# Retimed reload of the residual input and the wake-up rule after the DRAM transpose round trip

A Trainium2 kernel in Tile, reviewed for correctness before it was run.

## The reference

~~~python
import math
import jax
import jax.numpy as jnp
from jax import lax
import numpy as np
D_MODEL = 2048
BATCH = 1
SEQ = 256
DEPTH = 2
D_MIX = D_MODEL
N_GROUPS = 4
GROUP_W = D_MIX // N_GROUPS
HEAD_DIM = 128
N_HEADS = GROUP_W // HEAD_DIM
DIFF_QK_DIM = HEAD_DIM // 2
MOBA_BLOCK = 256
MOBA_TOPK = 3
MOBA_Q_CHUNK = 64
GLA_DK = HEAD_DIM // 2
GLA_DV = HEAD_DIM
GLA_RANK = 16
GLA_TAU = 16.0
GLA_CHUNK = 64
Q_BLOCK = 128
ROPE_THETA = 500000.0
ROPE_FRACTION = 4
RMS_EPS = 1e-6
FOX_F_BIAS_CENTER = 3.0
SEGMENTS = (
    ("fox_q", GROUP_W), ("fox_k", GROUP_W), ("fox_v", GROUP_W),
    ("fox_f", N_HEADS), ("fox_g", GROUP_W),
    ("diff_q", GROUP_W), ("diff_k", GROUP_W), ("diff_v", GROUP_W), ("diff_g", GROUP_W),
    ("moba_q", GROUP_W), ("moba_k", GROUP_W), ("moba_v", GROUP_W), ("moba_g", GROUP_W),
    ("gla_q", N_HEADS * GLA_DK), ("gla_k", N_HEADS * GLA_DK), ("gla_v", N_HEADS * GLA_DV),
    ("gla_a", GLA_RANK), ("gla_g", GROUP_W),
)
D_IN = sum(w for _, w in SEGMENTS)
kernel_name = "hymba_fox_diff_moba_gla_block"
def rms_norm(x, g):
    xf = x.astype(jnp.float32)
    y = xf * lax.rsqrt(jnp.mean(xf * xf, axis=-1, keepdims=True) + RMS_EPS)
    return (y * g.astype(jnp.float32)).astype(x.dtype)
def split_columns(proj):
    parts, off = {}, 0
    for name, width in SEGMENTS:
        parts[name] = proj[..., off:off + width]
        off += width
    return parts
def to_heads(t, d):
    b, s, _ = t.shape
    return t.reshape(b, s, -1, d).transpose(0, 2, 1, 3)
def from_heads(t):
    b, h, s, d = t.shape
    return t.transpose(0, 2, 1, 3).reshape(b, s, h * d)
def diff_pair(t):
    b, s, _ = t.shape
    t = t.reshape(b, s, N_HEADS, 2, DIFF_QK_DIM).transpose(3, 0, 2, 1, 4)
    return t[0], t[1]
def query_blocks(t, block):
    b, h, s, d = t.shape
    return t.reshape(b, h, s // block, block, d).transpose(2, 0, 1, 3, 4)
def merge_query_blocks(o):
    n, b, h, blk, d = o.shape
    return o.transpose(1, 2, 0, 3, 4).reshape(b, h, n * blk, d)
def rope_table(seq, rot_dim):
    inv_freq = ROPE_THETA ** (-jnp.arange(0, rot_dim, 2, dtype=jnp.float32) / rot_dim)
    ang = jnp.arange(seq, dtype=jnp.float32)[:, None] * inv_freq[None, :]
    return jnp.cos(ang), jnp.sin(ang)
def partial_rope(t, cos, sin):
    half = cos.shape[-1]
    rot = 2 * half
    t1, t2, rest = t[..., :half], t[..., half:rot], t[..., rot:]
    c = cos.astype(t.dtype)
    s = sin.astype(t.dtype)
    return jnp.concatenate([t1 * c - t2 * s, t1 * s + t2 * c, rest], axis=-1)
def forgetting_attention(q, k, v, log_f):
    b, h, s_len, d = q.shape
    cum = jnp.cumsum(log_f.astype(jnp.float32), axis=-1)
    n_blk = s_len // Q_BLOCK
    cum_blocks = cum.reshape(b, h, n_blk, Q_BLOCK).transpose(2, 0, 1, 3)
    k_pos = jnp.arange(s_len)
    scale = d ** -0.5
    def block(args):
        i, q_i, c_i = args
        logits = jnp.einsum("bhqd,bhkd->bhqk", q_i, k, preferred_element_type=jnp.float32) * scale
        logits = logits + c_i[..., :, None] - cum[:, :, None, :]
        q_pos = i * Q_BLOCK + jnp.arange(Q_BLOCK)
        logits = jnp.where(k_pos[None, :] <= q_pos[:, None], logits, -jnp.inf)
        p = jax.nn.softmax(logits, axis=-1)
        return jnp.einsum("bhqk,bhkd->bhqd", p.astype(v.dtype), v)
    out = lax.map(block, (jnp.arange(n_blk), query_blocks(q, Q_BLOCK), cum_blocks))
    return merge_query_blocks(out)
def differential_attention(q1, q2, k1, k2, v, lam):
    s_len, d = q1.shape[2], q1.shape[3]
    n_blk = s_len // Q_BLOCK
    k_pos = jnp.arange(s_len)
    scale = d ** -0.5
    def block(args):
        i, q1_i, q2_i = args
        q_pos = i * Q_BLOCK + jnp.arange(Q_BLOCK)
        causal = k_pos[None, :] <= q_pos[:, None]
        def probs(q_i, k_full):
            logits = jnp.einsum("bhqd,bhkd->bhqk", q_i, k_full, preferred_element_type=jnp.float32) * scale
            return jax.nn.softmax(jnp.where(causal, logits, -jnp.inf), axis=-1)
        p = probs(q1_i, k1) - lam * probs(q2_i, k2)
        return jnp.einsum("bhqk,bhkd->bhqd", p.astype(v.dtype), v)
    out = lax.map(block, (jnp.arange(n_blk), query_blocks(q1, Q_BLOCK), query_blocks(q2, Q_BLOCK)))
    return merge_query_blocks(out)
def moba_attention(q, k, v):
    b, h, s_len, d = q.shape
    n_blk = -(-s_len // MOBA_BLOCK)
    pad = n_blk * MOBA_BLOCK - s_len
    widths = ((0, 0), (0, 0), (0, pad), (0, 0))
    qp, kp, vp = (jnp.pad(t, widths) for t in (q, k, v))
    k_blocks = kp.reshape(b, h, n_blk, MOBA_BLOCK, d)
    v_blocks = vp.reshape(b, h, n_blk, MOBA_BLOCK, d)
    k_mean = jnp.mean(k_blocks.astype(jnp.float32), axis=3)
    n_sel = min(MOBA_TOPK, n_blk)
    scale = d ** -0.5
    gather = jax.vmap(jax.vmap(lambda blocks, idx: blocks[idx]))
    def chunk(args):
        c, q_c = args
        q_pos = c * MOBA_Q_CHUNK + jnp.arange(MOBA_Q_CHUNK)
        own = (c * MOBA_Q_CHUNK) // MOBA_BLOCK
        gate = jnp.einsum("bhqd,bhnd->bhqn", q_c.astype(jnp.float32), k_mean)
        gate = jnp.where(jnp.arange(n_blk) < own, gate, -jnp.inf)
        _, top_idx = lax.top_k(gate, n_sel)
        sel_ok = jnp.arange(n_sel) < own
        k_sel = gather(k_blocks, top_idx)
        v_sel = gather(v_blocks, top_idx)
        s_sel = jnp.einsum("bhqd,bhqjld->bhqjl", q_c, k_sel, preferred_element_type=jnp.float32) * scale
        s_sel = jnp.where(sel_ok[:, None], s_sel, -jnp.inf).reshape(b, h, MOBA_Q_CHUNK, n_sel * MOBA_BLOCK)
        k_own = lax.dynamic_slice_in_dim(kp, own * MOBA_BLOCK, MOBA_BLOCK, axis=2)
        v_own = lax.dynamic_slice_in_dim(vp, own * MOBA_BLOCK, MOBA_BLOCK, axis=2)
        s_own = jnp.einsum("bhqd,bhld->bhql", q_c, k_own, preferred_element_type=jnp.float32) * scale
        own_pos = own * MOBA_BLOCK + jnp.arange(MOBA_BLOCK)
        s_own = jnp.where(own_pos[None, :] <= q_pos[:, None], s_own, -jnp.inf)
        p = jax.nn.softmax(jnp.concatenate([s_sel, s_own], axis=-1), axis=-1).astype(v.dtype)
        p_sel = p[..., :n_sel * MOBA_BLOCK].reshape(b, h, MOBA_Q_CHUNK, n_sel, MOBA_BLOCK)
        p_own = p[..., n_sel * MOBA_BLOCK:]
        return (jnp.einsum("bhqjl,bhqjld->bhqd", p_sel, v_sel)
                + jnp.einsum("bhql,bhld->bhqd", p_own, v_own))
    n_chunk = (n_blk * MOBA_BLOCK) // MOBA_Q_CHUNK
    out = lax.map(chunk, (jnp.arange(n_chunk), query_blocks(qp, MOBA_Q_CHUNK)))
    return merge_query_blocks(out)[:, :, :s_len]
def gla_chunked(q, k, v, log_a):
    b, h, s_len, dk = q.shape
    dv = v.shape[-1]
    qf = q.astype(jnp.float32) * dk ** -0.5
    kf = k.astype(jnp.float32)
    vf = v.astype(jnp.float32)
    gf = log_a.astype(jnp.float32)
    qc, kc, vc, gc = (query_blocks(t, GLA_CHUNK) for t in (qf, kf, vf, gf))
    causal = jnp.tril(jnp.ones((GLA_CHUNK, GLA_CHUNK), dtype=bool))[..., None]
    def step(state, inp):
        q_i, k_i, v_i, g_i = inp
        cum = jnp.cumsum(g_i, axis=2)
        rel = jnp.where(causal, cum[:, :, :, None, :] - cum[:, :, None, :, :], -jnp.inf)
        scores = jnp.einsum("bhtd,bhsd,bhtsd->bhts", q_i, k_i, jnp.exp(rel))
        o = (jnp.einsum("bhts,bhsv->bhtv", scores, v_i)
             + jnp.einsum("bhtd,bhdv->bhtv", q_i * jnp.exp(cum), state))
        last = cum[:, :, -1:, :]
        state = (jnp.exp(last[:, :, 0, :])[..., None] * state
                 + jnp.einsum("bhsd,bhsv->bhdv", k_i * jnp.exp(last - cum), v_i))
        return state, o
    state0 = jnp.zeros((b, h, dk, dv), jnp.float32)
    _, out = lax.scan(step, state0, (qc, kc, vc, gc))
    return merge_query_blocks(out).astype(v.dtype)
def hybrid_layer(x, layer_idx, norm_g, w_in, fox_fb, diff_lam, diff_norm_g,
                 gla_wa2, gla_ba, gla_norm_g, w_out, rope_diff, rope_moba):
    h = rms_norm(x, norm_g)
    p = split_columns(jnp.einsum("bsd,de->bse", h, w_in))
    log_f = jax.nn.log_sigmoid((p["fox_f"] + fox_fb).astype(jnp.float32)).transpose(0, 2, 1)
    fox = forgetting_attention(to_heads(p["fox_q"], HEAD_DIM), to_heads(p["fox_k"], HEAD_DIM),
                               to_heads(p["fox_v"], HEAD_DIM), log_f)
    fox = from_heads(fox) * jax.nn.silu(p["fox_g"])
    lambda_init = 0.8 - 0.6 * math.exp(-0.3 * layer_idx)
    lf = diff_lam.astype(jnp.float32)
    lam = jnp.exp(jnp.sum(lf[0] * lf[1])) - jnp.exp(jnp.sum(lf[2] * lf[3])) + lambda_init
    q1, q2 = diff_pair(p["diff_q"])
    k1, k2 = diff_pair(p["diff_k"])
    q1, q2, k1, k2 = (partial_rope(t, *rope_diff) for t in (q1, q2, k1, k2))
    diff = differential_attention(q1, q2, k1, k2, to_heads(p["diff_v"], HEAD_DIM), lam)
    diff = rms_norm(diff, diff_norm_g) * (1.0 - lambda_init)
    diff = from_heads(diff) * jax.nn.silu(p["diff_g"])
    mq = partial_rope(to_heads(p["moba_q"], HEAD_DIM), *rope_moba)
    mk = partial_rope(to_heads(p["moba_k"], HEAD_DIM), *rope_moba)
    moba = moba_attention(mq, mk, to_heads(p["moba_v"], HEAD_DIM))
    moba = from_heads(moba) * jax.nn.silu(p["moba_g"])
    a_logit = jnp.einsum("bsr,re->bse", p["gla_a"], gla_wa2) + gla_ba
    log_a = jax.nn.log_sigmoid(a_logit.astype(jnp.float32)) / GLA_TAU
    gla = gla_chunked(to_heads(p["gla_q"], GLA_DK), to_heads(p["gla_k"], GLA_DK),
                      to_heads(p["gla_v"], GLA_DV), to_heads(log_a, GLA_DK))
    gla = from_heads(rms_norm(gla, gla_norm_g)) * jax.nn.silu(p["gla_g"])
    mixed = jnp.concatenate([fox, diff, moba, gla], axis=-1)
    return x + jnp.einsum("bse,ed->bsd", mixed, w_out)
def setup_inputs(seed: int = 0) -> dict:
    key = jax.random.key(seed)
    ks = jax.random.split(key, 11)
    f32 = jnp.float32
    nrm = jax.random.normal
    x = nrm(ks[0], (BATCH, SEQ, D_MODEL), f32)
    norm_g = 1.0 + 0.02 * nrm(ks[1], (DEPTH, D_MODEL), f32)
    w_in = nrm(ks[2], (DEPTH, D_MODEL, D_IN), f32) * D_MODEL ** -0.5
    fox_fb = FOX_F_BIAS_CENTER + 0.1 * nrm(ks[3], (DEPTH, N_HEADS), f32)
    diff_lam = 0.1 * nrm(ks[4], (DEPTH, 4, DIFF_QK_DIM), f32)
    diff_norm_g = 1.0 + 0.02 * nrm(ks[5], (DEPTH, HEAD_DIM), f32)
    gla_wa2 = nrm(ks[6], (DEPTH, GLA_RANK, N_HEADS * GLA_DK), f32) * GLA_RANK ** -0.5
    gla_ba = 0.1 * nrm(ks[7], (DEPTH, N_HEADS * GLA_DK), f32)
    gla_norm_g = 1.0 + 0.02 * nrm(ks[8], (DEPTH, GLA_DV), f32)
    w_out = nrm(ks[9], (DEPTH, D_MIX, D_MODEL), f32) * D_MIX ** -0.5
    final_norm_g = 1.0 + 0.02 * nrm(ks[10], (D_MODEL,), f32)
    return {"x": x, "norm_g": norm_g, "w_in": w_in, "fox_fb": fox_fb, "diff_lam": diff_lam,
            "diff_norm_g": diff_norm_g, "gla_wa2": gla_wa2, "gla_ba": gla_ba,
            "gla_norm_g": gla_norm_g, "w_out": w_out, "final_norm_g": final_norm_g}
def reference(x, norm_g, w_in, fox_fb, diff_lam, diff_norm_g, gla_wa2, gla_ba,
              gla_norm_g, w_out, final_norm_g):
    s_len = x.shape[1]
    rope_diff = rope_table(s_len, DIFF_QK_DIM // ROPE_FRACTION)
    rope_moba = rope_table(s_len, HEAD_DIM // ROPE_FRACTION)
    for l in range(DEPTH):
        x = hybrid_layer(x, l, norm_g[l], w_in[l], fox_fb[l], diff_lam[l], diff_norm_g[l],
                         gla_wa2[l], gla_ba[l], gla_norm_g[l], w_out[l], rope_diff, rope_moba)
    return rms_norm(x, final_norm_g)
_drawn_inputs = setup_inputs
def setup_inputs(seed=0):
    import zlib
    import numpy as np
    out = dict(_drawn_inputs(seed))
    spreads = {}
    factors = {'fox_fb': 54.248,
     'diff_norm_g': 8.0,
     'gla_ba': 3.264,
     'gla_norm_g': 7.087,
     'final_norm_g': 8.205}
    for name, (base, spread) in spreads.items():
        noise = np.random.default_rng([zlib.crc32(name.encode()), seed]).standard_normal(out[name].shape)
        drawn = base * np.exp(spread * noise) if base else spread * noise
        out[name] = jnp.asarray(drawn.astype(out[name].dtype))
    for name, factor in factors.items():
        out[name] = (out[name] * factor).astype(out[name].dtype)
    return out
~~~

## The kernel before

This version passed the check below.

Parts that the change does not touch are left out, as marked.

~~~python
import math
from collections import deque
from contextlib import ExitStack
from functools import partial
import ml_dtypes
import numpy as np
import concourse.bass as bass
import concourse.tile as tile
from concourse import mybir
from concourse._compat import with_exitstack
F32 = mybir.dt.float32
F32R = mybir.dt.float32r
BF16 = mybir.dt.bfloat16
U8 = mybir.dt.uint8
AF = mybir.ActivationFunctionType
OP = mybir.AluOpType
AX = mybir.AxisListType
P = 128
SEQ = 256
D = 2048
DEPTH = 2
KT = D // P
H = 4
HD = 128
GW = 512
EPS = 1e-6
GLA_LEVELS = (64, 32, 16, 8, 4, 2, 1)
NL = len(GLA_LEVELS)
GLA_TAU = 16.0
NEG = -1.0e30
RAW_BUFS = 5
PART_BUFS = 4
WARM = (512,) * 7 + (256,)
HALVED = 3
X_AFTER = (4, 10, 16, 22)
MIDDLE = ("gla_v", "fox_q", "fox_k", "fox_v", "fox_g", "diff_q", "diff_k", "moba_q", "moba_k", "diff_g", "moba_g", "moba_v", "diff_v")
NAMES = ("moba_v", "diff_v")
PAIR = tuple(3 + MIDDLE.index(z) for z in NAMES)
FORMS_AT = {i: (3, 6, 8) for i in range(3, 12)}
FORMS_AT[12] = (3,)
FORM_ORDER = ("p2", "p5", "p3", "p1", "p6", "p7", "p4")
BY_DMA = True
SUM_OF = {"p5": 3, "p3": 0, "p6": 1, "p7": 2}
PLAIN_OF = {"p1": (0, 0), "p2": (8, 0), "p4": (8, 1)}
T4 = 14
KEPT = 2
PATIENCE = 0
AHEAD = 3.0
STALL = 0.3
LEAD = 1.5
HANDOVER = 0.2
SOON = 0.5
LANDED = 1.5
SAFE = 1.0
ROOM = 2.0
BEFORE_LO = 1.5
BEFORE_HI = 1.5
WRITE = 5.0
READ = 7.5
FACTORS = (1.0, -1.0, 0.125)
ORDER = (3, 0, 1, 2)
GROUPS = {"fox": 0, "dif": 1, "mob": 2, "gla": 3}
STEP_W = 1024
PART_W = 1088
DIFF_HALF = 8
MOBA_HALF = 16
SEGMENTS = (
    ("fox_q", 512), ("fox_k", 512), ("fox_v", 512), ("fox_f", 4), ("fox_g", 512),
    ("diff_q", 512), ("diff_k", 512), ("diff_v", 512), ("diff_g", 512),
    ("moba_q", 512), ("moba_k", 512), ("moba_v", 512), ("moba_g", 512),
    ("gla_q", 256), ("gla_k", 256), ("gla_v", 512), ("gla_a", 16), ("gla_g", 512),
)
COL = {}
_off = 0
for _n, _w in SEGMENTS:
    COL[_n] = _off
    _off += _w
D_IN = _off
TYPES = {"f": np.float32, "b": ml_dtypes.bfloat16}
def _constants():
    i = np.arange(P)
    tables, at = {"f": [], "b": []}, {}
    def put(name, a, kind="f"):
        parts = tables[kind]
        at[name] = (sum(x.shape[1] for x in parts), a.shape[1])
        parts.append(np.ascontiguousarray(a, TYPES[kind]))
    put("ident", np.eye(P))
    put("after", (i[:, None] > i[None, :]))
    put("upto", -1.0 * (i[:, None] <= i[None, :]))
    put("heads", np.stack([i < 64, i >= 64], 1))
    put("neg", np.where(i[None, :] > i[:, None], NEG, 0.0), "b")
    masks = []
    for h in GLA_LEVELS:
        blk, second = i // (2 * h), (i // h) % 2 == 1
        masks.append(((blk[:, None] == blk[None, :]) & ~second[:, None])[:, second])
    put("masks", np.concatenate(masks, 1), "b")
    for name, half in (("rope_d", DIFF_HALF), ("rope_m", MOBA_HALF)):
        rot = 2 * half
        inv = np.float32(500000.0) ** (-np.arange(0, rot, 2, dtype=np.float32) / np.float32(rot))
        ang = np.arange(SEQ, dtype=np.float32)[None, :] * inv[:, None]
        cs = np.concatenate([np.cos(ang), np.cos(ang), -np.sin(ang), np.sin(ang)], 0)
        put(name, cs.reshape(2 * rot, 2, P).transpose(2, 1, 0).reshape(P, -1))
    return {k: np.concatenate(v, 1) for k, v in tables.items()}, at
CONST, CAT = _constants()
def _blocks():
    def whole(name):
        return [(COL[name], 512)]
    def block(w, l, cols, kind="rows", groups=(0, 1, 2, 3)):
        kts = [g * 4 + i for g in groups for i in range(4)]
        n = sum(z for _, z in cols)
        return {"w": w, "l": l, "cols": cols, "n": n, "kind": kind, "kts": kts, "per": 4 if n * 4 <= STEP_W else 2}
    out = []
    for l in range(DEPTH):
        for cols in (
            [(COL["gla_a"], 348)],
            [(COL["gla_q"], 512)],
            [(COL["gla_g"] + 332, 180), (COL["fox_f"], 4), (COL["fox_v"], 164)],
            *([(COL["fox_v"] + 164, 348)] if name == "fox_v" else whole(name) for name in MIDDLE),
        ):
            out.append(block("w_in", l, cols))
        for chunk in range(4):
            cut = l + 1 == DEPTH and chunk == 3
            out.append(block("w_out", l, [(chunk * 512, 256 if cut else 512)], "rows", (3, 0, 1, 2)))
    out.append(block("w_out", DEPTH - 1, [(D - 256, 256)], "apart", (3, 0, 1, 2)))
    return out
_BLOCKS = _blocks()
LAYER = 20
FIRST = tuple(l * LAYER + i for l in range(DEPTH) for i in range(3))
def _pair_steps(l):
    raws = {"p1": ("11",), "p3": ("22",), "p7": ("11",), "p2": ("21",)}
    if not BY_DMA:
        raws.update({"p6": ("22",), "p4": ("21",)})
    return [{"pair": l, "form": f, "c": c, "from": [(q, c) for q in raws.get(f, ())], "first": c == 0, "last": c == 3}
            for f in FORM_ORDER for c in range(4)]
def _steps():
    steps = []
    for i, b in enumerate(_BLOCKS):
        if b["w"] == "w_in" and i % LAYER in PAIR:
            continue
        per = b["per"]
        for j in range(0, KT, per):
            key = (i // LAYER * LAYER, j // 4, j if i < 3 and j < 4 else 4, i) if i in FIRST else (i, 0, 0, i)
            if b["w"] == "w_out" and b["cols"][0][0] < 1536:
                chunk = b["cols"][0][0] // 512
                later = j // 4
                key = (i - chunk, later if j >= 8 else 1, 0, i)
            steps.append((key, len(steps), {"block": i, "kts": b["kts"][j:j + per], "first": j == 0, "last": j + per == KT}))
    steps = [s for _, _, s in sorted(steps, key=lambda z: z[:2])]
    for l in range(DEPTH):
        rest = deque(_pair_steps(l))
        for i, places in FORMS_AT.items():
            own = [k for k, s in enumerate(steps) if s.get("block") == l * LAYER + i]
            for z, at in enumerate(places):
                steps.insert(own[0] + at + z, rest.popleft())
        assert not rest
    at, where = 0, {}
    def place(key, size):
        nonlocal at
        if key not in where:
            where[key] = at
            at += size
        return where[key]
    for s in steps:
        if "pair" in s:
            s["at"] = {q: place((s["pair"], q), P * 1024) for q in s["from"] + [("12", s["c"])] * (s["form"] == FORM_ORDER[0])}
        else:
            s["at"] = place(len(where), P * len(s["kts"]) * _BLOCKS[s["block"]]["n"])
    return steps, where
def pair_part(q, c):
    kts = [(8 if q[0] == "2" else 0) + c * 2 + i for i in range(2)]
    return kts, COL[NAMES[int(q[1]) - 1]]
def in_steps(w_in, w_out):
    w, (steps, where) = {"w_in": w_in, "w_out": w_out}, _steps()
    flat = np.empty(sum(a.size for a in w.values()), np.float32)
    def keep(at, for_kt):
        a = np.stack(for_kt, 1).reshape(-1)
        flat[at:at + a.size] = a
    for s in steps:
        if "pair" in s:
            continue
        b = _BLOCKS[s["block"]]
        keep(s["at"], [np.concatenate([w[b["w"]][b["l"], k * P:(k + 1) * P, c:c + n] for c, n in b["cols"]], 1) for k in s["kts"]])
    for key, at in where.items():
        if isinstance(key, tuple):
            l, (kts, col) = key[0], pair_part(*key[1])
            keep(at, [w_in[l, k * P:(k + 1) * P, col:col + 512] for k in kts])
    return flat
def bcast_rows(ap1d, offset, n):
    return bass.AP(tensor=ap1d.tensor, offset=ap1d.offset + offset, ap=[[0, P], [1, n]])
class Times:
    def __init__(self):
        self.now, self.latest, self.ends = 0.0, 0.0, {}
    def name(self, a):
        return getattr(getattr(a, "tensor", a), "name", None)
    def of(self, *operands):
        return max((self.ends.get(self.name(a), 0.0) for a in operands if hasattr(a, "shape")), default=0.0)
    def end(self, out, at):
        self.ends[self.name(out)] = at
        self.latest = max(self.latest, at)
class Timed:
    def __init__(self, eng, times, fixed, per):
        self.eng, self.times, self.fixed, self.per, self.tail = eng, times, fixed, per, 0.0
    def __getattr__(self, name):
        f = getattr(self.eng, name)
        def call(*args, **kw):
            operands = [a for a in (*args, *kw.values()) if hasattr(a, "shape")]
            n = max(int(np.prod(a.shape[1:])) for a in operands)
            start = max(self.tail, self.times.now, self.times.of(*operands[1:]))
            self.tail = start + self.fixed + self.per * n
            for a in (args[0], kw.get("accum_out")):
                if a is not None:
                    self.times.end(a, self.tail + HANDOVER)
            return f(*args, **kw)
        return call
    def move(self, out, src, us, **kw):
        self.times.end(out, max(self.times.now, self.times.of(src)) + us)
        self.eng.dma_start(out, src, **kw)
class Slots:
    def __init__(self, pool, name, n, **kw):
        self.pool, self.name, self.kw = pool, name, kw
        self.free = deque(range(n))
        self.held = {}
        self.younger = None
    def get(self, shape, dt=F32):
        i = self.free.popleft()
        t = self.pool.tile(shape, dt, name=f"{self.name}{i}", tag=f"{self.name}{i}", bufs=1)
        self.held[id(t)] = (i, t)
        return t
    def take(self, shape, dt=F32):
        while not self.free or (self.younger and len(self.free) <= KEPT * self.younger()):
            yield
        return self.get(shape, dt)
    def put(self, *tiles):
        for t in tiles:
            self.free.append(self.held.pop(id(t))[0])
class Halves:
    def __init__(self, slots):
        self.slots, self.held, self.spare = slots, {}, deque()
    @property
    def free(self):
        return self.spare or self.slots.free
    def get(self, shape, dt=F32):
        if not self.spare:
            four = self.slots.get([P, 1024])
            self.spare.extend((four, i) for i in range(2))
        four, i = self.spare.popleft()
        t = four[:, i * 512:i * 512 + int(np.prod(shape[1:]))]
        if len(shape) > 2:
            names = "abcd"[:len(shape) - 1]
            t = t.rearrange(f"p ({' '.join(names)}) -> p {' '.join(names)}", **dict(zip(names, shape[1:])))
        self.held[id(t)] = (four, i, t)
        return t
    def take(self, shape, dt=F32):
        while not self.spare and (not self.slots.free or len(self.slots.free) <= KEPT * self.slots.younger()):
            yield
        return self.get(shape, dt)
    def put(self, *tiles):
        for t in tiles:
            four, i, _ = self.held.pop(id(t))
            other = [z for z in self.spare if z[0] is four]
            if other:
                self.spare.remove(other[0])
                self.slots.put(four)
            else:
                self.spare.append((four, i))
@with_exitstack
def hybrid_trunk(
    ctx: ExitStack,
    tc: tile.TileContext,
    x: bass.AP,
    xt: bass.AP,
    norm_gt: bass.AP,
    weights: bass.AP,
    fox_fb: bass.AP,
    diff_lam: bass.AP,
    diff_norm_gt: bass.AP,
    gla_wa2: bass.AP,
    gla_ba: bass.AP,
    gla_norm_gt: bass.AP,
    final_norm_g: bass.AP,
    const: bass.AP,
    const_b: bass.AP,
    out: bass.AP,
):
    nc = tc.nc
    times = Times()
    v_ = Timed(nc.vector, times, 0.07, 1.043e-3)
    a_ = Timed(nc.scalar, times, 0.16, 0.84e-3)
    g_ = Timed(nc.gpsimd, times, 2.0, 1e-3)
    q_ = Timed(nc.sync, times, 0.0, 0.0)
    t_ = nc.tensor
    cp = ctx.enter_context(tc.tile_pool(name="cp", bufs=1))
    big = ctx.enter_context(tc.tile_pool(name="big", bufs=1))
    wst = ctx.enter_context(tc.tile_pool(name="wst", bufs=1))
    wk = ctx.enter_context(tc.tile_pool(name="wk", bufs=1))
    sm = ctx.enter_context(tc.tile_pool(name="sm", bufs=4))
    mm = ctx.enter_context(tc.tile_pool(name="mm", bufs=1, space=bass.MemoryType.PSUM))
    sd = ctx.enter_context(tc.tile_pool(name="sd", bufs=1, space=bass.MemoryType.PSUM))
    dr = ctx.enter_context(tc.tile_pool(name="dr", bufs=1, space=bass.MemoryType.DRAM))
    ctx.enter_context(tc.manual_schedule())
    s4 = Slots(wk, "four", T4)
    s2 = Halves(s4)
    s8 = Slots(wk, "eight", 1)
    side = Slots(sd, "side", 2)
    far = Slots(dr, "far", 6)
    kept = dr.tile([P, 2 * D], F32, name="kept")
    def take_side():
        yield SAFE
        return (yield from side.take([P, 1024]))
    def take_both():
        yield SAFE
        while len(side.free) < 2:
            yield
        return [side.get([P, 1024]) for _ in range(2)]
    tasks = []
    ranks = {"now": 0, "task": None, "v": AHEAD, "a": AHEAD}
    ready = {}
    env = {}
    wakes = {}
    ends = {}
    def given_out(key):
        ready[key] = max(times.latest, ends.get(ranks["task"], 0.0))
    def tick(limited=True):
        if not limited:
            times.now += STALL
        for t in list(tasks):
            if v_.tail > times.now + ranks["v"] or a_.tail > times.now + ranks["a"]:
                break
            for _ in range(3):
                if wakes[id(t)] > times.now + LEAD:
                    break
                times.latest, ranks["now"], ranks["task"] = 0.0, ranks[id(t)], id(t)
                try:
                    more = next(t)
                except StopIteration:
                    tasks.remove(t)
                    del ranks[id(t)], wakes[id(t)], ends[id(t)]
                    break
                ends[id(t)] = max(ends[id(t)], times.latest)
                wakes[id(t)] = ends[id(t)] + LEAD + more if more else times.latest
        ranks["now"], ranks["task"], times.latest = 0, None, 0.0
    def begin(task, l, gi=None):
        rank = ranks["now"] if gi is None else l * 4 + ORDER.index(gi)
        ranks[id(task)], wakes[id(task)], ends[id(task)] = rank, times.latest, times.latest
        tasks.append(task)
    s4.younger = lambda: len({ranks[id(t)] for t in tasks if ranks[id(t)] < ranks["now"]})
    def until(key):
        while key not in ready:
            yield
        times.latest = max(times.latest, ready[key])
        yield
    def matmul(out, lhsT, rhs, start, stop, tiles=1, **kw):
        n = int(np.prod(rhs.shape[1:]))
        times.now += (n * 4 if lhsT.dtype == F32 else n + 32) / 2400.0 / tiles
        times.end(out, times.now + HANDOVER)
        t_.matmul(out, lhsT, rhs, start=start, stop=stop, **kw)
    def transpose(out, src):
        times.now += 0.109
        times.end(out, times.now + HANDOVER)
        t_.transpose(out, src, ident)
    def spawn(task):
        box = []
        def run():
            box.append((yield from task))
        begin(run(), 0)
        return box
    def joined(box):
        while not box:
            yield
        return box[0]
    def turned(pool, srcs, drop, what):
        x = sum(z.shape[2] for z in srcs)
        t = yield from pool.take([P, x * P])
        to, at = t.rearrange("p (j x r) -> p j x r", j=4, r=32), 0
        for z in srcs:
            v_.transpose(to[:, :, at:at + z.shape[2]], z)
            at += z.shape[2]
        drop()
        yield
        d = yield from far.take([4, 32, 4, x * 32])
        for i in range(4):
            q_.move(d[:, :, i].rearrange("j c f -> c j f"), t[32 * i:32 * i + 32].rearrange("c (j f) -> c j f", j=4), WRITE)
        yield
        g_.move(t, d.rearrange("j c i f -> (j c) (i f)"), READ)
        far.put(d)
        yield
        return t, t.rearrange("p (i x r) -> p x i r", i=4, r=32)
    def squares(rows):
        return [rows.rearrange("p m (h j c) -> p j (m h) c", j=4, c=32)]
    def in_squares(t):
        return t.rearrange("p x (i r) -> p x i r", r=32)
    def put_in_order(pool, t, v, scale=1.0):
        z = yield from s4.take([P, v.shape[1], P])
        a_.activation(in_squares(z), v, AF.Copy, scale=scale)
        pool.put(t)
        return z
    ct = cp.tile([P, CONST["f"].shape[1]], F32, name="ct")
    ngt = cp.tile([P, DEPTH, KT], F32, name="ngt")
    xs = big.tile([P, 2, D], F32, name="xs")
    def cst(name):
        o, n = CAT[name]
        return ct[:, o:o + n]
    ident = cst("ident")
    since = [cst("after"), cst("upto")]
    heads = cst("heads")
    masks = cp.tile([P, NL, 64], U8, name="masks")
    fb = cp.tile([P, DEPTH, H], F32, name="fb")
    dng = cp.tile([P, DEPTH], F32, name="dng")
    gng = cp.tile([P, DEPTH], F32, name="gng")
    wa = cp.tile([P, DEPTH, 256], F32R, name="wa")
    neg_b = cp.tile([P, P], BF16, name="neg_b")
    neg4 = neg_b[:, None, :].to_broadcast([P, H, P])
    halfpow = cp.tile([P, 8], F32, name="halfpow")
    rootpow = cp.tile([P, 2], F32, name="rootpow")
    at = cp.tile([P, SEQ], F32R, name="at")
    an = cp.tile([P, 2, 4, 32], F32, name="an")
    qx = cp.tile([P, 2, P], F32, name="qx")
    lam = cp.tile([P, DEPTH], F32, name="lam")
    ls2 = cp.tile([P, DEPTH, 2], F32, name="ls2")
    tq = cp.tile([P, 2, NL, 2, 64], F32, name="tq")
    one = cp.tile([P, 1], F32, name="one")
    fz = cp.tile([P, 2, P], F32, name="fz")
    ones = nc.const_aps.tensor(1.0, [P, 512], BF16)
    nc.vector.memset(halfpow, -0.5)
    nc.vector.memset(rootpow, 0.5)
    nc.vector.memset(one, 1.0)
    def keep_warm(widths):
        warm = side.get([P, 1024])
        for n in widths:
            t_.matmul(warm[:, :n], ones[:, :P], ones[:, :n], start=True, stop=True)
        side.put(warm)
    keep_warm(WARM)
    def constants():
        yield from until(("h", 0, 3))
        a_.move(ct, const, 4.5)
        w3 = s2.get([P, DEPTH, 256])
        g_.memset(w3, 0.0)
        for i in range(0, 96, 32):
            nc.scalar.dma_start(w3[i:i + 16], gla_wa2.rearrange("l r e -> r l e"))
            a_.move(w3[i + 16:i + 17].rearrange("p l e -> p (l e)"), gla_ba.rearrange("(o l) e -> o (l e)", o=1), 5.0)
        yield
        hi_of(wa, w3)
        yield
        lo_of(wa[64:96], w3[64:96], wa[64:96])
        s2.put(w3)
        given_out("constants")
        yield from until(("r", 0))
        c, n = CAT["masks"]
        mb = s4.get([P, n], BF16)
        a_.move(mb, const_b[:, c:c + n], 5.0)
        yield
        v_.tensor_copy(masks.rearrange("p l t -> p (l t)"), mb)
        s4.put(mb)
        given_out("masks")
        lamt = s2.get([P, DEPTH, 4, 64])
        a_.move(lamt.rearrange("p l a d -> p (l a d)"), bcast_rows(diff_lam, 0, DEPTH * 256), 5.0)
        nc.scalar.dma_start(dng, diff_norm_gt)
        c, n = CAT["neg"]
        nc.scalar.dma_start(neg_b, const_b[:, c:c + n])
        nc.scalar.dma_start(gng, gla_norm_gt)
        nc.scalar.dma_start(fb.rearrange("p l h -> p (l h)"), bcast_rows(fox_fb, 0, DEPTH * H))
        yield
        lp = s2.get([P, DEPTH, 2, 64])
        for l in range(DEPTH):
            v_.tensor_mul(lp[:, l], lamt[:, l, 0:4:2], lamt[:, l, 1:4:2])
            v_.tensor_reduce(ls2[:, l], lp[:, l], axis=AX.X, op=OP.add)
        s2.put(lp, lamt)
        yield
        a_.activation(ls2, ls2, AF.Exp)
        yield
        for l in range(DEPTH):
            li = 0.8 - 0.6 * math.exp(-0.3 * l)
            v_.scalar_tensor_tensor(lam[:, l:l + 1], ls2[:, l, 0:1], li, ls2[:, l, 1:2], op0=OP.add, op1=OP.subtract)
            v_.tensor_scalar(dng[:, l:l + 1], dng[:, l:l + 1], 1.0 - li, None, op0=OP.mult)
    hTp = big.tile([P, KT, 2, SEQ], F32R, name="hTp")
    hT = [hTp[:, :, 0], hTp[:, :, 1]]
    mT = [big.tile([P, KT, SEQ], F32R, name="mTh"), big.tile([P, KT, SEQ], F32R, name="mTl")]
    def before_pow(ss, n, inv):
        t = sm.tile([P, 8], F32, name="pw")
        v_.tensor_scalar(t[:, :n], ss, inv, EPS, op0=OP.mult, op1=OP.add)
        return t[:, :n]
    def power(dst, t, n):
        g_.tensor_tensor(dst, t, halfpow[:, :n], op=OP.pow)
    def hi_of(hi, src, scale=1.0):
        a_.activation(hi, src, AF.Copy, scale=scale)
    def lo_of(lo, src, hi):
        v_.tensor_sub(lo, src, hi.bitcast(F32))
    def square_sum(parts, m, c, i):
        junk = s2.get([P, 512])
        n = c.stop - c.start
        a_.activation(junk[:, :n], xs[:, m, c], AF.Square, accum_out=parts[:, m, i:i + 1])
        s2.put(junk)
    def split_x(z, l, chunk):
        t = yield from s4.take([P, 4, SEQ])
        for k in range(4):
            a_.activation(t[:, k].rearrange("p (m i r) -> p m i r", m=2, r=32), z[:, k::4], AF.Copy,
                          scale=ngt[:, l, chunk * 4 + k:chunk * 4 + k + 1])
        yield
        hi, lo = (h[:, chunk * 4:chunk * 4 + 4] for h in hT)
        hi_of(hi, t)
        yield
        lo_of(lo, t, hi)
        s4.put(t)
        given_out(("h", l, chunk))
    def make_hT(l, chunk, parts):
        yield
        c = slice(chunk * 512, chunk * 512 + 512)
        rows = [xs[:, m, c].rearrange("p (k j c) -> p j k c", j=4, c=32) for m in range(2)]
        box = spawn(turned(s4, rows, lambda: None, "h"))
        yield
        for m in range(2):
            square_sum(parts, m, c, chunk)
        given_out(("sq", l, chunk))
        t, z = yield from joined(box)
        yield from split_x(z, l, chunk)
        s4.put(t)
    def row_stats(l, parts):
        for c in range(4):
            yield from until(("sq", l, c))
        yield
        ss = sm.tile([P, 2], F32, name="ssum", bufs=2)
        v_.tensor_reduce(ss, parts[:, :, 0:4], axis=AX.X, op=OP.add)
        t = before_pow(ss, 2, 1.0 / D)
        r = sm.tile([P, 2], F32, name="rstd", bufs=2)
        power(r, t, 2)
        know_rows(l, r)
    def know_rows(l, r):
        for k in FACTORS:
            env["r", l, k] = r if k == 1.0 else sm.tile([P, 2], F32, name=f"r{k}", bufs=2)
            if k != 1.0:
                v_.tensor_scalar(env["r", l, k], r, k, None, op0=OP.mult)
        env["r", l] = r
        given_out(("r", l))
    def rows_of(l, ps, dst, func=AF.Copy, factor=1.0):
        r = env["r", l, factor]
        for m in range(2):
            a_.activation(dst[:, m], ps[m], func, scale=r[:, m:m + 1])
    def split_group(l, gi, t):
        hi, lo = (z[:, gi * 4:gi * 4 + 4].rearrange("p h (m t) -> p m h t", m=2) for z in mT)
        src = t.rearrange("p (m h) t -> p m h t", m=2)
        yield from until(("paired", l, gi))
        hi_of(hi, src)
        yield
        lo_of(lo, src, hi)
        s4.put(t)
        given_out(("m", l, gi))
    def gated_rows(o, ops, rs, sg):
        mixed = yield from s4.take([P, 2, GW])
        for m in range(2):
            for h in range(H):
                a_.activation(mixed[:, m, h * P:(h + 1) * P], o[:, m, h], AF.Copy, scale=rs[:, m, h:h + 1])
            yield
        side.put(ops)
        v_.tensor_mul(mixed, mixed, sg)
        s4.put(sg)
        yield
        return mixed
    def finish_rows(l, gi, o, ops, scale, sg, g):
        sq = yield from s4.take([P, 2, H, HD])
        a_.activation(sq, o, AF.Square)
        yield
        ss = sm.tile([P, 2, H], F32, name="ssh")
        v_.tensor_reduce(ss, sq, axis=AX.X, op=OP.add)
        s4.put(sq)
        if scale is not None:
            v_.tensor_mul(ss, ss, scale)
            v_.tensor_mul(ss, ss, scale)
        t = before_pow(ss.rearrange("p m h -> p (m h)"), 8, 1.0 / HD)
        rs = sm.tile([P, 2, H], F32, name="rsh")
        power(rs.rearrange("p m h -> p (m h)"), t, 8)
        yield
        yield
        if scale is not None:
            v_.tensor_mul(rs, rs, scale)
        mixed = yield from gated_rows(o, ops, rs, sg)
        t, v = yield from turned(s4, squares(mixed), lambda: s4.put(mixed), "rows")
        z = yield from put_in_order(s4, t, v, g)
        yield
        yield from split_group(l, gi, z)
    def log_sigmoid(dst, xin, e):
        a_.activation(e, xin, AF.Abs)
        a_.activation(e, e, AF.Exp, scale=-1.0)
        yield
        a_.activation(e, e, AF.Ln, bias=1.0)
        yield
        v_.scalar_tensor_tensor(dst, xin, 0.0, e, op0=OP.min, op1=OP.subtract)
# ... lines 587 to 598 left out
    def gla_turn(l, t):
# ... lines 600 to 604 left out
        dgs = sm.tile([P, 2, H], F32, name="dgs", bufs=2)
# ... lines 606 to 612 left out
    def gla_gate(l, ps):
        r, sg = env["r", l], env["gla_sg", l]
        vn = s4.get([P, 2, GW])
        fx = sm.tile([P, 2, H], F32, name="fx", bufs=2)
# ... lines 617 to 634 left out
    def gla(l):
# ... lines 636 to 657 left out
        F = yield from s2.take([P, 2, 2, P])
# ... lines 659 to 759 left out
    def scores(m, ps, qT, kT, parts=None):
        S = ps.rearrange("p (h j s) -> p j h s", j=2, h=H) if m else ps.rearrange("p (j h s) -> p j h s", j=2, h=H)
# ... lines 762 to 771 left out
    def softmax_part(m, ps, S, scale, su, forget=None):
# ... lines 773 to 775 left out
        mx = sm.tile([P, H], F32, name="mx")
# ... lines 777 to 780 left out
        nb = sm.tile([P, H], F32, name="nb")
# ... lines 782 to 798 left out
    def attend(l, gi, name, qT, kT, forget=None, together=False):
        su = sm.tile([P, 2, H], F32, name="su")
        rs = sm.tile([P, 2, H], F32, name="rs")
# ... lines 802 to 886 left out
    def fox_forget(l, fx):
# ... lines 888 to 890 left out
        e = sm.tile([P, 2, H], F32, name="fe", bufs=2)
# ... lines 892 to 901 left out
        c = sm.tile([H, 2, P], F32, name="cum", bufs=2)
# ... lines 903 to 966 left out
    def diff(l):
# ... lines 968 to 972 left out
        su = [sm.tile([P, 2, H], F32, name="su") for _ in range(2)]
# ... lines 974 to 982 left out
        def least(S, n, axis):
            mx = sm.tile([P, n], F32, name=f"mx{n}")
            v_.tensor_reduce(mx, S, axis=axis, op=OP.max)
            nb = sm.tile([P, n], F32, name=f"nb{n}")
# ... lines 987 to 989 left out
        S = ps.rearrange("p (i h s) -> p i h s", i=2, h=H)
# ... lines 991 to 1011 left out
        T = [z.rearrange("p (h j s) -> p j h s", j=2, h=H) for z in pair]
# ... lines 1013 to 1031 left out
        rs = [sm.tile([P, 2, H], F32, name="rs") for _ in range(2)]
        for i in range(2):
            v_.reciprocal(rs[i], su[i])
        c = sm.tile([P, 2, H], F32, name="nr")
# ... lines 1036 to 1065 left out
    def residual(chunk):
        def done(l, ps):
# ... lines 1068 to 1070 left out
            if chunk == 0:
                env["parts", l + 1] = sm.tile([P, 2, 5], F32, name="parts", bufs=2)
# ... lines 1073 to 1088 left out
    def final_part(chunk, c):
# ... lines 1090 to 1099 left out
        if chunk == 3:
            yield
            base = sm.tile([P, 2], F32, name="base", bufs=1)
            v_.tensor_reduce(base, parts[:, :, 0:4], axis=AX.X, op=OP.add)
            v_.tensor_scalar(base, base, D * EPS, None, op0=OP.add)
            root = sm.tile([P, 2], F32, name="root", bufs=1)
# ... lines 1106 to 1109 left out
    def final_rows(m, ps):
# ... lines 1111 to 1117 left out
        r = sm.tile([P, 1], F32, name="rf", bufs=2)
# ... lines 1119 to 1170 left out
    def load_pair(kind, s, q):
# ... lines 1172 to 1174 left out
        raw = wst.tile([P, STEP_W], F32, name="raw", bufs=RAW_BUFS).rearrange("p (j c) -> p j c", j=2)
# ... lines 1176 to 1196 left out
    def load(i):
# ... lines 1198 to 1203 left out
        raw = wst.tile([P, STEP_W], F32, name="raw", bufs=RAW_BUFS)
# ... lines 1205 to 1232 left out
    def first_rms():
# ... lines 1234 to 1254 left out
        r = sm.tile([P, 2], F32, name="rstd", bufs=2)
        power(r, t, 2)
        know_rows(0, r)
    def parts_of(s):
        per, n = s["block"]["per"], s["block"]["n"]
        for name in ("hi", "lo"):
# ... lines 1261 to 1263 left out
            t = wst.tile([P, PART_W], F32R, name=name, bufs=PART_BUFS)
# ... lines 1265 to 1311 left out
    def form_parts(s):
# ... lines 1313 to 1316 left out
        for name in ("hi", "lo"):
            s[name] = wst.tile([P, PART_W], F32R, name=name, bufs=PART_BUFS)[:, :1024].rearrange("p (j c) -> p j c", j=2)
# ... lines 1319 to 1454 left out
    def take_bank(keep=True):
# ... lines 1456 to 1459 left out
        return k, mm.tile([P, 512], F32, name=f"mm{k}", bufs=1)
# ... lines 1461 to 1464 left out
    last_of = {l: max(i for i, s in enumerate(plan) if s.get("pair") == l) for l in range(DEPTH)}
    x_at = {last_of[l] + k: (l, c) for l in range(DEPTH) for c, k in enumerate(X_AFTER)}
    load_more()
    nc.scalar.activation(halfpow, halfpow, AF.Copy)
# ... lines 1469 to 1537 left out
_INS = ["x", "xt", "norm_gt", "weights", "fox_fb", "diff_lam", "diff_norm_gt", "gla_wa2", "gla_ba", "gla_norm_gt",
        "final_norm_g", "const", "const_b"]
def kernel(**inputs):
# ... lines 1541 to 1552 left out
    for name in _INS:
        a = given[name]
        arrays[f"in_{name}"] = a
        args.append(nc.dram_tensor(f"in_{name}", a.shape, mybir.dt.from_np(a.dtype), kind="ExternalInput").ap())
    args.append(nc.dram_tensor("out_0", (1, SEQ, D), F32, kind="ExternalOutput").ap())
# ... lines 1558 to 1562 left out
~~~

## The change

The change tunes the emission schedule of the two-layer trunk. The four chunks of x needed by the residual are fetched later, spread over the first output-projection steps, so that these loads stay clear of the last input-projection weights. A task that turns a tile through DRAM now resumes only when the time model says the read has landed, so its dependent instructions do not reach an engine queue early and block other work. The arithmetic and the buffers are meant to stay the same.

~~~diff
--- before.py
+++ after.py
@@ -31,9 +31,9 @@
 RAW_BUFS = 5
 PART_BUFS = 4
 WARM = (512,) * 7 + (256,)
 HALVED = 3
-X_AFTER = (4, 10, 16, 22)
+X_AFTER = (14, 18, 22, 26)
 MIDDLE = ("gla_v", "fox_q", "fox_k", "fox_v", "fox_g", "diff_q", "diff_k", "moba_q", "moba_k", "diff_g", "moba_g", "moba_v", "diff_v")
 NAMES = ("moba_v", "diff_v")
 PAIR = tuple(3 + MIDDLE.index(z) for z in NAMES)
 FORMS_AT = {i: (3, 6, 8) for i in range(3, 12)}
@@ -49,9 +49,9 @@
 STALL = 0.3
 LEAD = 1.5
 HANDOVER = 0.2
 SOON = 0.5
-LANDED = 1.5
+LANDED = 0.01
 SAFE = 1.0
 ROOM = 2.0
 BEFORE_LO = 1.5
 BEFORE_HI = 1.5
@@ -382,9 +382,9 @@
             q_.move(d[:, :, i].rearrange("j c f -> c j f"), t[32 * i:32 * i + 32].rearrange("c (j f) -> c j f", j=4), WRITE)
         yield
         g_.move(t, d.rearrange("j c i f -> (j c) (i f)"), READ)
         far.put(d)
-        yield
+        yield LANDED
         return t, t.rearrange("p (i x r) -> p x i r", i=4, r=32)
     def squares(rows):
         return [rows.rearrange("p m (h j c) -> p j (m h) c", j=4, c=32)]
     def in_squares(t):
~~~

## The check

The check is the build for the chip, then a run in the instruction-level simulator with its race detector on. The run must end, and the outputs must be finite and agree with the reference within bounds. The ways it can end:

A. it passes
B. a data race: two accesses to the same memory (SBUF, PSUM or DRAM) that nothing orders, a PSUM bank conflict among them
C. a semaphore race: a wait that different increments can meet, or an increment or clear that is not ordered with a wait and can change what the wait sees
D. deadlock or hang: instructions wait on each other for ever, whether the build finds the cycle, the simulator stops, or the run times out
E. NaN or inf turns up in an output or on the way
F. wrong values: finite, but they differ from the reference by more than the check allows
G. a read of memory that was never written or still holds another tile's data, or an access out of bounds
H. the build refuses the kernel: no space, an operand or instruction that the hardware rules do not allow, or a check of the builder such as low-precision accumulation
I. the chip stops the program with an error

## The review, before the run

The change touches emission order only. No shape, dtype, operand or formula differs. The context enters `tc.manual_schedule()`, so the order in which the Python generators emit is the order each engine sees. Tile still derives the semaphores. The questions are whether any write now follows a read that needs it, and whether a slot count or wait can fail.

**X_AFTER against the plan.**
- `x_at = {last_of[l] + k: (l, c)}`. `FORMS_AT` places 9·3 + 1 = 28 pair steps, which equals 7 forms times 4. The last sits after three steps of block 12.
- After it come five steps of block 12 (k = 1–5) and eight of block 13 (k = 6–13). Blocks 14 and 15 are the pair and are skipped.
- Output-projection chunks 0, 1 and 2 start at k = 14, 18 and 22, four steps each for j < 8. Six steps for j = 8, 10 follow (26–31), then six for j = 12, 14 (32–37).
- Chunk 0 therefore ends at k = 33, chunk 1 at 35 and chunk 2 at 37. Chunk 3 takes 38–45 in layer 0. In layer 1 it takes 38–41, with block 40 at 42–45.
- The new places 14, 18, 22 and 26 all exist in both layers. Each precedes the end of its chunk by at least 15 steps. The reload is emitted before `residual(chunk)` uses it, whether it hangs on the load of a step or on its processing.
- The keys stay distinct and the layers do not collide.

**Reuse of `xs`.** The pair phase probably borrows `xs`: the "12" quarter is 4·1024 floats per partition, exactly the size of `xs`. The danger is a reload emitted before the last form is read. Moving the first reload from +4 to +14 makes that order safer, even with weight loads five steps ahead (`RAW_BUFS = 5`). The next layer writes `xs` only after its own first blocks, and `make_hT` reads `xs` before the changed yield.

**`yield LANDED`.**
- In `tick`, a truthy `more` sets `wakes = ends + LEAD + more`, and the task runs once `wakes <= now + LEAD`. It therefore waits until `now >= ends + 0.01`. The value 0.01 is truthy, so it does not fall back to the plain-yield branch.
- `ends` includes the `READ` time, because `g_.move` calls `times.end`. The wait is finite, since `times.now` grows with matmuls and by `STALL` in unlimited ticks.
- Data correctness does not rest on this clock. The reader of `t` still depends on the DMA through Tile.

**DRAM slots.** `far.put(d)` stays directly after the read is emitted, so the six `far` slots are not held longer.

**`s4` slots.** Each turned tile is held about 1.5 µs longer in the model. `take` spins when nothing is free and keeps a reserve by rank. A delay that always ends adds no new hold-and-wait edge.

**Small rotating tiles (`sm`, four buffers).** One layer needs two `su` from `attend` (fox and moba) plus two from `diff`, which makes four. `rs` counts the same. `rsh` and `ssh` need two. A later wake-up does not raise these counts within a layer.

**mT and PSUM.** `split_group` still waits for `("paired", l, gi)` before writing `mT`. `gated_rows` puts its side tile back before `finish_rows` calls `turned`, so the longer wait holds no PSUM.

**Uninitialised reads and numerics.** Every tile has the same writer as before, and the results should be unchanged apart from timing.

**Least trust.** The non-waiting `get` calls, such as `vn = s4.get([P, 2, GW])` in `gla_gate` and `s2.get` in `square_sum`, raise an error on an empty deque. Longer holding could in principle expose one, and other uses of `LANDED` may lie in code not shown. At `gla_gate` only the early tasks of the layer should be live against 14 slots, so exhaustion looks unlikely. A Python-level stall over `s4` or `side` is the next concern.

Chances: A 0.89, B 0.01, C 0.005, D 0.035, E 0.005, F 0.015, G 0.01, H 0.025, I 0.005.

Forecast: A.

## The result

The version passed the check. It also gave the right result on a Trainium2 chip.

## An earlier try

An earlier version of this change gave wrong values:

~~~text
output 0 (1, 256, 2048): relative error 2.325e-01 (under 2e-2 is asked for); farthest at (0, 171, 1742): -3.4541127681732178 for -27.968137741088867
~~~

From that version to this one:

~~~diff
--- before.py
+++ after.py
@@ -26,36 +26,37 @@
 EPS = 1e-6
 GLA_LEVELS = (64, 32, 16, 8, 4, 2, 1)
 NL = len(GLA_LEVELS)
 GLA_TAU = 16.0
 NEG = -1.0e30
 RAW_BUFS = 5
 PART_BUFS = 4
 WARM = (512,) * 7 + (256,)
 HALVED = 3
-X_AFTER = (24, 30, 36, 42)
+X_AFTER = (14, 18, 22, 26)
 MIDDLE = ("gla_v", "fox_q", "fox_k", "fox_v", "fox_g", "diff_q", "diff_k", "moba_q", "moba_k", "diff_g", "moba_g", "moba_v", "diff_v")
 NAMES = ("moba_v", "diff_v")
 PAIR = tuple(3 + MIDDLE.index(z) for z in NAMES)
 FORMS_AT = {i: (3, 6, 8) for i in range(3, 12)}
 FORMS_AT[12] = (3,)
 FORM_ORDER = ("p2", "p5", "p3", "p1", "p6", "p7", "p4")
 BY_DMA = True
 SUM_OF = {"p5": 3, "p3": 0, "p6": 1, "p7": 2}
 PLAIN_OF = {"p1": (0, 0), "p2": (8, 0), "p4": (8, 1)}
 T4 = 14
 KEPT = 2
 PATIENCE = 0
 AHEAD = 3.0
 STALL = 0.3
 LEAD = 1.5
 HANDOVER = 0.2
 SOON = 0.5
+LANDED = 0.01
 SAFE = 1.0
 ROOM = 2.0
 BEFORE_LO = 1.5
 BEFORE_HI = 1.5
 WRITE = 5.0
 READ = 7.5
 FACTORS = (1.0, -1.0, 0.125)
 ORDER = (3, 0, 1, 2)
 GROUPS = {"fox": 0, "dif": 1, "mob": 2, "gla": 3}
@@ -376,19 +377,19 @@
             at += z.shape[2]
         drop()
         yield
         d = yield from far.take([4, 32, 4, x * 32])
         for i in range(4):
             q_.move(d[:, :, i].rearrange("j c f -> c j f"), t[32 * i:32 * i + 32].rearrange("c (j f) -> c j f", j=4), WRITE)
         yield
         g_.move(t, d.rearrange("j c i f -> (j c) (i f)"), READ)
         far.put(d)
-        yield
+        yield LANDED
         return t, t.rearrange("p (i x r) -> p x i r", i=4, r=32)
     def squares(rows):
         return [rows.rearrange("p m (h j c) -> p j (m h) c", j=4, c=32)]
     def in_squares(t):
         return t.rearrange("p x (i r) -> p x i r", r=32)
     def put_in_order(pool, t, v, scale=1.0):
         z = yield from s4.take([P, v.shape[1], P])
         a_.activation(in_squares(z), v, AF.Copy, scale=scale)
         pool.put(t)
~~~

## Which parts matter

Each of these was run through the same check:

- the change without its part at lines 35 to 35 (from `X_AFTER = (4, 10, 16, 22)`) of the kernel before: passed the check
- the change without its part at lines 53 to 53 (from `LANDED = 1.5`) of the kernel before: passed the check
- the change without its part at lines 386 to 386 (from `yield`) of the kernel before: passed the check

## Why

**The reload places decide, and each lies before its reader.** `x_at` adds `X_AFTER` to the index of the last pair step of a layer. After that step come five steps of block 12 (k = 1–5) and eight of block 13 (k = 6–13); the two pair blocks are skipped.

The sort key then interleaves output-projection chunks 0, 1 and 2:
- The first four steps of each chunk are k = 14–17, 18–21 and 22–25.
- The pairs for j = 8, 10 are k = 26–31.
- The last pairs are k = 32–33, 34–35 and 36–37, so the chunks end at 33, 35 and 37.

Chunk 3 differs by layer. In layer 0 it is 512 wide and takes 38–45. In layer 1 `cut` makes it 256 wide, so `per` is 4 and it takes 38–41. The other 256 columns are the block appended after the loop, at 42–45.

The new places 14, 18, 22 and 26 come 19, 17, 15 and, in layer 1, 15 steps before the end of their chunk. The residual should therefore read an `xs` whose reload has already been emitted, and Tile orders that read behind the DMA.

**The earlier try shows the slip.** It used `X_AFTER = (24, 30, 36, 42)`. In layer 0, place 42 is still inside chunk 3. In layer 1 the 256-wide block ends at 41, so place 42 is one step past its end.

The farthest error is at column 1742, inside 1536–1791, exactly the columns of that cut block. The likely reading, which supposes that `x_at` does not act several steps ahead of the step's processing, is that the residual of those columns was emitted before their reload. Tile keeps the order in which the code emits, so it sees no fault and the values are finite but wrong.

**The pause is not the cause.** The run with the new `X_AFTER` and the old plain `yield` passed. The earlier try also had the plain `yield`, and it had no `LANDED` at all. It still ran to an output, so no code it executed read that name. The two versions therefore differ in effect only in `X_AFTER`, one right and one wrong.

**`yield LANDED` is a modelled time, not a synchronisation.** `wakes[id(t)] = ends[id(t)] + LEAD + more if more else times.latest` is tested against `times.now + LEAD`. The plain form may resume a task 1.5 before the modelled end of the read; the new one resumes it no earlier than 0.01 after the task's latest modelled end.

The tile `t` is written by `g_.move(t, d.rearrange(...), READ)` before the yield and read after it. In both forms the reader is emitted after the DMA, and Tile adds the wait. Both forms, and `LANDED = 1.5`, passed. A value of 0 would only fall back to the plain branch (not run).

**Slots.** `far.put(d)` still follows the emission of the read. The turned tile from `s4` is held a little longer. A `get` on an empty deque would raise during the build. The build succeeded with pauses of 0.01 and 1.5, so 14 slots were enough there.

**The other direction.** A reload emitted too early could meet another use of `xs`. The places 4, 10, 16, 22 passed, with the old and with the new yield, and the new ones are all later.

**Not settled.** Lines left out decide whether `x_at` acts when a step is loaded or when it is consumed, and what `xs` holds before the reload. How far beyond 14, 18, 22, 26 the places may go was not run, nor which of 24, 30 and 36 alone would be harmless. No timing is shown, so whether the change is faster is open.

## On a chip

The version also gave the right result on a Trainium2 chip, so for this run the value question is closed. The DRAM write and the read of it are issued from different queues: the Trainium skill's "DMA: Bandwidth & Descriptors" says that the ordering between two such DMAs is the full completion semaphore, and that a shared engine or queue is no substitute. That wait has to come from Tile, not from the modelled delay, and the race detector, which covers DRAM, reported no unordered pair. For the program as built, whether `WRITE`, `READ` and `LANDED` match real durations should affect speed and not values, and nothing shown measures it.

## The review in hindsight

The forecast was right. The step that decided it was the count of steps after the last pair step, kept apart by layer: "In layer 1 it takes 38–41, with block 40 at 42–45", followed by "Each precedes the end of its chunk by at least 15 steps". The same count, applied to place 42 of the earlier try, puts that reload past the end of the cut chunk, and the reported column 1742 agrees.

The reading of `tick` was also right: a truthy pause only moves the wake-up, and data order comes from Tile. The doubt that "other uses of `LANDED` may lie in code not shown" is now closed, because the earlier try ran without that name. That `xs` is borrowed in the pair phase was marked as probable and stays unshown.

## What to carry to other kernels

When a table of step offsets decides where a reload is emitted, count the steps of every layer separately and compare each offset with the step at which the reloaded data is first read. A block that is cut narrower in one layer ends earlier there, and one shared offset can be inside the chunk in one layer and past it in the next. Automatic dependency tracking keeps the emitted order, so a reload emitted after its reader can give finite wrong values and no error. A pause in the emitting program changes the emission order, so check that each reader is still emitted after its writer and that no slot pool runs out or stalls while tiles are held longer.
